# Transformer layer: differential and dilated-window attention, gated feed-forward, prompt and paged decode

A Trainium2 kernel in raw Bass, and a series of changes to it. Each change is traced through the code, then its result is given.

Five engine programs run side by side and are ordered only by semaphores. The sync engine loads weight chunks, cache pages and window states and issues DRAM-to-DRAM copies that shift the window states; ScalarE and GpSimd split each weight chunk into a high and a low part for the tensor engine. The prompt's projection and attention pieces (`main(p)`) are interleaved with 53 steps over paged and windowed keys and values, where values trail keys by `LAG`. PSUM areas such as `X` and `Y` are shared by many uses, numbered by `X_NO` and `Y_NO`, and handed back through `x_free` and `y_free`. After attention come the output projection, the gated feed-forward loops and the final stores, and the sync engine waits for its outstanding output DMAs before it ends.

## The inputs

The reference program's inputs, by name, type and shape:

~~~text
x_prompt: float32 [1, 512, 1024]
x_sample: float32 [8, 8, 1024]
cache_k_diff: float32 [1, 320, 128, 4, 128]
cache_v_diff: float32 [1, 320, 128, 4, 128]
page_table: int32 [8, 32]
state_k_win: float32 [1, 8, 2048, 8, 64]
state_v_win: float32 [1, 8, 2048, 8, 64]
norm_attn_g: float32 [1, 1024]
w_in: float32 [1, 1024, 3072]
lambda_q1: float32 [1, 64]
lambda_k1: float32 [1, 64]
lambda_q2: float32 [1, 64]
lambda_k2: float32 [1, 64]
subln_g: float32 [1, 128]
w_out: float32 [1, 1024, 1024]
norm_ffn_g: float32 [1, 1024]
w_gate: float32 [1, 1024, 2816]
w_up: float32 [1, 1024, 2816]
w_down: float32 [1, 2816, 1024]
norm_final_g: float32 [1024]
~~~

## The kernel

This version passes the check below. Parts that the changes do not touch are left out, as marked.

~~~python
import math
import numpy as np
import concourse.bass as bass
from concourse import mybir
F32 = mybir.dt.float32
F32R = mybir.dt.float32r
I32 = mybir.dt.int32
ALU = mybir.AluOpType
ACT = mybir.ActivationFunctionType
AX = mybir.AxisListType
ds = bass.ds
P = 128
D = 1024
KT = D // P
SEQ, DB, DT = 512, 8, 8
NS = DB * DT
NT = SEQ + NS
HALF = NT // 2
NBLK = 5
ROWS = [P, P, P, P, NS]
PAST, PAGE, NPAGES, NPOOL = 4096, 128, 32, 320
WBUF, QKVB = 2048, 512
FF = 2816
FT = FF // P
SCALE = 64 ** -0.5
LAMBDA_INIT = 0.8 - 0.6 * math.exp(-0.3 * 0)
EPS, SUB_EPS = 1e-6, 1e-5
NEG = -1e30
CW = 1408
DOWN_K = FT // 2
DIL = ((128, 1), (512, 4), (2048, 16))
WPAGES = 10
MINI_W = 2 * NS - 2 * DT
C_COS, C_SIN = 0, NT
C_WMASK = 2 * NT
C_DMASK = C_WMASK + SEQ
C_ID = C_DMASK + SEQ
C_LW = C_ID + P
C_MINI = C_LW + WPAGES * P
C_FLAGS = C_MINI + 2 * MINI_W
C_END = C_FLAGS + 3
def log_count(delta):
    delta = np.asarray(delta)
    n = sum(((delta >= 0) & (delta <= w) & (delta % d == 0)).astype(np.int64) for w, d in DIL)
    return np.where(n > 0, np.log(np.maximum(n, 1)) / SCALE, NEG).astype(np.float32)
# ... lines 46 to 70 left out
ITEMS = 2 * DB // 2
QUADS = [8] * 4 + [3] * 4
FIRST = [sum(QUADS[:it]) for it in range(ITEMS)]
KSLOTS = sum(QUADS)
LAG = 8
SLOTS = KSLOTS + LAG + 1
SCOLS = PAST + 2 * NS
WCOLS = WPAGES * P + NS
def item_of(q):
    it = max(i for i in range(ITEMS) if FIRST[i] <= q)
    return it, q - FIRST[it]
def pages_of(q):
    it, g = item_of(q)
    return 2 if it >= 4 and g == 2 else 4
def is_last(q):
    it, g = item_of(q)
    return g == QUADS[it] - 1
def has_k(t):
    return 0 <= t < KSLOTS
def has_v(t):
    return 0 <= t - LAG < KSLOTS
def col0(it, g):
    return 512 * g + (0 if it < 4 else WCOLS * ((it - 4) % 3))
def mini0(it):
    return PAST + NS * (it % 2) if it < 4 else col0(it, 0) + WPAGES * P
def chunk_cols(it, c):
    if it < 4:
        return (col0(it, 2 * c), 1024) if c < 4 else (mini0(it), NS)
    return (col0(it, 0), 1024) if c == 0 else (col0(it, 2), 256 + NS)
CHUNKS = [5] * 4 + [2] * 4
def den0(it):
    return 5 * (it % 2) if it < 4 else 10 + 2 * (it - 4)
def chunk_of(it, g):
    return g // 2
# ... lines 105 to 114 left out
TILES = 24
UNITS = KT * SEQ // P
ATTN = 8 * TILES + 2
PIECES = ATTN + 2 * (UNITS + 3)
PRE = 4
def kind_of(n):
    return n % 12 // 4
def tile_of(n):
    return 4 * (n // 12) + n % 4
def rope_no(n):
    return sum(kind_of(m) < 2 for m in range(n))
def tok_no(n):
    return sum(kind_of(m) > 0 for m in range(n))
GROUP_AT = {(9, 2): 0, (13, 2): 1, (21, 2): 2}
# ... lines 129 to 137 left out
def pieces(t, i):
    return range(upto(t, i - 1), upto(t, i))
# ... lines 140 to 147 left out
PAGE_NO = page_numbers()
# ... lines 149 to 182 left out
X_NO, Y_NO = x_order(), y_order()
EXP_NO = {what: k for k, what in enumerate(w for t in range(SLOTS) for i in range(8) for w in exps_at(t, i))}
def evacs_before(t):
    return t + sum(is_last(q) for q in range(t))
# ... lines 187 to 198 left out
LANDS = landings()
def half_end(t, h):
    return PAGE_NO[t, 4 * h + pages_of(t) - 1] + 1
def build(nc, ins, outs):
    from contextlib import ExitStack
    ctx = ExitStack()
    with ctx:
        cursor = [(nc.sbuf_base + 63) // 64 * 64]
        def region(nbytes):
            at = cursor[0]
            cursor[0] += nbytes
            return at
        def at(name, shape, offset, dt=F32):
            return nc.alloc_sbuf_tensor_at(name, shape, dt, offset=offset)
# ... lines 213 to 254 left out
        VR = region(16384)
# ... lines 256 to 259 left out
        SB = region(4 * SCOLS)
# ... lines 261 to 300 left out
        def psum(name, banks):
            return ctx.enter_context(nc.psum_tensor(name, [P, banks, 512], F32))
# ... lines 303 to 305 left out
        M = [main_ps[:, 0, :], main_ps[:, 1, :]]
        TB = [main_ps[:, 2, :], main_ps[:, 3, :]]
        X, Y = tr_ps[:, 0, :], tr_ps[:, 1, :]
        S, O = so_ps[:, 0, :], so_ps[:, 1, :]
        def sem(name):
            return ctx.enter_context(nc.semaphore(name))
# ... lines 312 to 323 left out
        rot_done, rope_cos, rope_sin, rope_done = sem("rot_done"), sem("rope_cos"), sem("rope_sin"), sem("rope_done")
        x_full, x_free, y_full, y_free = sem("x_full"), sem("x_free"), sem("y_full"), sem("y_free")
        k_stored = [sem("k_stored0"), sem("k_stored1")]
        ks_stored, v_stored = sem("ks_stored"), sem("v_stored")
# ... lines 328 to 343 left out
        pv_done = sem("pv_done")
        sub_sq_done, sub_rms, sub_rstd, sub_rstd2, sub_norm, mix_hi, mix_lo = (
            sem("sub_sq_done"), sem("sub_rms"), sem("sub_rstd"), sem("sub_rstd2"), sem("sub_norm"),
            sem("mix_hi"), sem("mix_lo"))
        sq_s_done, rms_s_done, rstd_s_done, norm_s_done = (
# ... lines 349 to 362 left out
        C_OUT, C_GU, C_DOWN, C_ALL = 24, 32, 32 + 2 * FT, 32 + 2 * FT + 16
        N_CONST = 8
        def norm_bank(blk, q):
            return (tr_ps[:, q], main_ps[:, q], main_ps[:, 2 + q])[blk % 3]
        block = ctx.enter_context(nc.Block())
        @block.sync
        def _(sp):
            consts = ins["consts"]
            def chunk(n, src):
                if n >= 2:
                    sp.wait_ge(w_lo_done, n - 1)
                sp.dma_start(w_raw[:, n % 2, :].rearrange("p (k c) -> p k c", c=P), src).then_inc(w_landed[n % 2], 16)
            view = w_in.rearrange("p k (s m c) -> p k s m c", s=2, m=3)
            def w_in_chunk(n):
                t = n % 4
                chunk(n, view[:, :, n // 12, kind_of(n), t * P:(t + 1) * P])
            COPIES = 4
            rows = (WBUF - DT) // COPIES
            def shift_window(name, b, q):
                src = ins["state_" + name].rearrange("l b r h d -> (l b) r (h d)")
                dst = outs[name + "_sample"].rearrange("l b r h d -> (l b) r (h d)")
                sp.dma_start(dst[ds(b, 1), q * rows:(q + 1) * rows, :], src[ds(b, 1), DT + q * rows:DT + (q + 1) * rows, :])\
                    .then_inc(copy_done, 16)
            shifts = [("k_win", b, q) for b in range(5) for q in range(COPIES)]
            x_rows = ins["x_prompt"].rearrange("o (b p) d -> p (o b) d", p=P)
            def load_x(blk):
                src = x_rows[:, blk, :] if blk < 4 else ins["x_sample"].rearrange("b t d -> (b t) d")
                sp.dma_start(x[0:ROWS[blk], blk, :], src).then_inc(x_in[blk], 16)
            for blk in range(NBLK):
                load_x(blk)
                if blk == 0:
                    sp.dma_start(g_rows[:, :], ins["norm_attn_g"].partition_broadcast(P)).then_inc(norm_in[0], 16)
                    sp.dma_start(ident[:, :], consts[:, C_ID:C_ID + P]).then_inc(norm_in[0], 16)
            w_in_chunk(0)
            w_in_chunk(1)
            sp.dma_start(rope_cs[:, :, :], consts[:, C_COS:C_COS + 2 * NT].rearrange("p (a n) -> p a n", a=2))\
                .then_inc(const_in, 16)
            sp.dma_start(small[:, 16:17], ins["subln_g"].rearrange("l p -> p l"),
                         allow_slow_non_contiguous=True).then_inc(const_in, 16)
# ... lines 402 to 406 left out
            def load_page(keys, q, i):
                it, g = item_of(q)
                h, k = divmod(i, 4)
                if k == 0 and g % 2 == 0:
                    first = (2 * it + h) * NPAGES + 4 * g
                    ids[keys, h] = nc.values_load_multi_w_load_instructions(
                        page_ids[0:1, first:first + 8], engines=[sp.engine], min_val=0, max_val=NPOOL - 1,
                        skip_runtime_bounds_check_because="page_table holds numbers of pages in the pool")[1]
                ring, landed, cache = (k_ring, k_landed, ck) if keys else (v_ring, v_landed, cv)
                page = ids[keys, h][4 * (g % 2) + k]
                sp.dma_start(ring[:, i, :], cache[ds(page, 1)].squeeze(0)).then_inc(landed[i], 16)
            def load_window(keys, q, h):
                it, g = item_of(q)
                b = 2 * (it - 4) + h
                ring, landed, state = (k_ring, k_landed, sk) if keys else (v_ring, v_landed, sv)
                if pages_of(q) == 4:
                    sp.dma_start(ring[:, 4 * h:4 * h + 4, :], state[b, :, 4 * g:4 * g + 4, :]).then_inc(landed[4 * h], 16)
                else:
                    for e in range(2):
                        sp.dma_start(ring[:, 4 * h + e, :],
                                     state[b, 96:P, 8 + 4 * e:12 + 4 * e, :].rearrange("p j c -> j p c"))\
                            .then_inc(landed[4 * h + e], 16)
            sp.wait_ge(const_in, 16 * N_CONST)
            for i in range(8):
                load_page(True, 0, i)
            def store_k(n):
                T = tile_of(n)
                sp.wait_ge(y_free, Y_NO["t", n] + 1)
                name = "k_diff_prompt" if T < 4 else "k_win_prompt"
                dst = outs[name].rearrange("l o (b p) h d -> p (l o b) (h d)", p=P)
                sp.dma_start(dst[:, :, (T % 4) * P:(T % 4 + 1) * P], k_stage[:, n % 2, :, :]).then_inc(k_stored[n % 2], 16)
            def store_group(g):
                s, keys = g // 2, g % 2 == 0
                sp.wait_ge(y_free, Y_NO["g", g] + 1)
                name, src, done = ("k", ks[:, :], ks_stored) if keys else ("v", v_s[:, s, :], v_stored)
                if s == 0:
                    sp.dma_start(outs[name + "_diff_sample"].rearrange("l b t h d -> (l b t) (h d)"), src).then_inc(done, 16)
                else:
                    dst = outs[name + "_win_sample"].rearrange("l b t h d -> (l b) t (h d)")
                    for b in range(DB):
                        sp.dma_start(dst[b, WBUF - DT:WBUF, :], src[b * DT:(b + 1) * DT, :]).then_inc(done, 16)
                if not keys:
                    dst = outs["v_diff_prompt" if s == 0 else "v_win_prompt"]
                    sp.dma_start(dst.rearrange("l o (b p) h d -> p (l o b) (h d)", p=P),
                                 v_tok[:, :, 512 * s:512 * s + 512]).then_inc(done, 16)
            def main(p):
                n, j = divmod(p, 8)
                if p < 8 * TILES:
                    if j == 0 and n + 2 < TILES:
                        w_in_chunk(n + 2)
                    if j == 7 and n and kind_of(n - 1) == 1:
                        store_k(n - 1)
                    if (n, j - 2) in GROUP_AT:
                        store_group(GROUP_AT[n, j - 2])
                    if (n, j) == (22, 4):
                        sp.wait_ge(w_lo_done, 23)
                        sp.dma_start(p_mask[:, :, :], consts[:, C_WMASK:C_WMASK + 2 * SEQ].rearrange("p (a n) -> p a n", a=2))\
                            .then_inc(mask_in, 16)
                if p == ATTN:
                    sp.wait_ge(w_lo_done, TILES)
                    sp.wait_ge(w_used, TILES)
                    sp.dma_start(lw[:, :], consts[:, C_LW:C_LW + WPAGES * P]).then_inc(lw_in, 16)
                if p == ATTN + 2:
                    store_group(3)
            for p in range(8 * PRE):
                main(p)
            sp.wait_ge(xn_t, NBLK)
            sp.wait_ge(sumsq_done, NBLK)
            for t in range(SLOTS):
                for i in range(8):
# ... lines 477 to 479 left out
                        load_page(True, t + 1, i)
                    elif has_k(t + 1) and k == 3:
                        sp.wait_ge(t_done, half_end(t, h))
                        load_window(True, t + 1, h)
                    for p in pieces(t, i):
                        main(p)
                    if has_v(t + 1) and k == 3:
                        q = t + 1 - LAG
                        if has_v(t):
                            sp.wait_ge(pv_half[h], q)
                        if item_of(q)[0] < 4:
                            for page in range(4):
                                load_page(False, q, 4 * h + page)
                        else:
                            load_window(False, q, h)
                    if t < LAG and i == 5:
                        shift_window(*shifts.pop(0))
                if t == KSLOTS:
                    sp.wait_ge(s_evac, KSLOTS + ITEMS)
                    sp.wait_ge(masked, UNITS)
                    for n in (24, 25):
                        sp.dma_start(c_raw[:, n % 2, 0:D].rearrange("p (k c) -> p k c", c=P),
                                     w_out[:, :, (n - 24) * P:(n - 23) * P]).then_inc(w_landed[n % 2], 16)
                if t == KSLOTS + 2:
                    sp.wait_ge(pv_done, UNITS)
                    sp.wait_ge(v_stored, 16 * (2 + DB + 1))
                    for blk in range(4):
                        load_x(blk)
            sp.wait_ge(pv_items, ITEMS)
            load_x(4)
            sp.dma_start(g_rows[:, :], ins["norm_ffn_g"].partition_broadcast(P)).then_inc(norm_in[1], 16)
            def c_chunk(n, j, cols, src):
                sp.wait_ge(w_lo_done, n - 1)
                sp.dma_start(c_raw[:, j, 0:cols * P].rearrange("p (k c) -> p k c", c=P), src).then_inc(w_landed[j], 16)
            for n in range(26, 32):
                c_chunk(n, n % 2, KT, w_out[:, :, (n - 24) * P:(n - 23) * P])
                for _ in range(2):
                    shift_window(*shifts.pop(0))
            sp.wait_ge(norm_s_done, 1)
            sp.dma_start(g_final[:, :], ins["norm_final_g"].partition_broadcast(P)).then_inc(norm_in[2], 16)
            def gate_up_chunks(t, copies):
                for j, w in enumerate((w_gate, w_up)):
                    c_chunk(t * 2 + (C_GU + j), j, KT, w[:, :, ds(t * P, P)])
                    shift_window(copies[0], copies[1], copies[2] + j)
            with sp.Fori(0, DB) as i:
                for half in range(2):
                    gate_up_chunks(i * 2 + half, ("v_win", i, 2 * half))
            with sp.Fori(0, DB - 5) as i:
                for half in range(2):
                    gate_up_chunks(i * 2 + (2 * DB + half), ("k_win", i + 5, 2 * half))
            with sp.Fori(0, KT) as m:
                c_chunk(m * 2 + C_DOWN, 0, DOWN_K, w_down[:, 0:DOWN_K, ds(m * P, P)])
                c_chunk(m * 2 + (C_DOWN + 1), 1, DOWN_K, w_down[:, DOWN_K:FT, ds(m * P, P)])
            yp = outs["y_prompt"].rearrange("o (b p) d -> p (o b) d", p=P)
            ys = outs["y_sample"].rearrange("b t d -> (b t) d")
            for blk in range(NBLK):
                sp.wait_ge(y_scaled, blk + 1)
                sp.dma_start(yp[:, blk, :] if blk < 4 else ys, x[0:ROWS[blk], blk, :]).then_inc(y_out, 16)
            sp.wait_ge(y_out, 16 * NBLK)
            sp.wait_ge(copy_done, 16 * 2 * DB * COPIES)
            sp.wait_ge(k_stored[0], 16 * 4)
            sp.wait_ge(k_stored[1], 16 * 4)
            sp.wait_ge(ks_stored, 16 * (1 + DB))
            sp.wait_ge(v_stored, 16 * (2 + DB + 1))
        @block.gpsimd
        def _(pool):
            def split(n):
                pool.wait_ge(w_hi_done, n + 1)
                nc.gpsimd.tensor_tensor(w_lo[:, n % 2, :], w_raw[:, n % 2, :],
                                        w_hi[:, n % 2, :].bitcast(F32), ALU.subtract).then_inc(w_lo_done, 1)
# ... lines 550 to 561 left out
            def main(p):
                n, j = divmod(p, 8)
                if p < 8 * TILES and j == 2 and n + 1 < TILES:
                    split(n + 1)
            nc.gpsimd.memset(ones[:, :], 1.0).then_inc(ones_set, 1)
            nc.gpsimd.memset(q_bd[:, :, :, :, :], 0.0).then_inc(qbd_zero, 1)
            split(0)
            for p in range(8 * PRE):
                main(p)
            pool.wait_ge(qbd_zero, 1)
            split_first = upto(0, 0)
            for p in range(8 * PRE, split_first):
                main(p)
            fetch_q(0)
# ... lines 576 to 583 left out
            for g in range(4):
                r = sub_r[g // 2][:, g % 2, :]
                pool.wait_ge(sub_rstd, 2 * g + 2)
                nc.gpsimd.tensor_tensor(r, r, oT[:, g, :], ALU.mult).then_inc(sub_rstd2, 1)
                pool.wait_ge(sub_rstd2, g + 1)
                nc.gpsimd.tensor_scalar(oT[:, g, :], r, g_sub8, None, ALU.mult).then_inc(sub_norm, 1)
            def c_split(n, j, width):
                pool.wait_ge(w_hi_done, n + 1)
                nc.gpsimd.tensor_tensor(c_lo[:, j, 0:width], c_raw[:, j, 0:width],
                                        c_hi[:, j, 0:width].bitcast(F32), ALU.subtract).then_inc(w_lo_done, 1)
            for n in range(24, 32):
                c_split(n, n % 2, D)
            with pool.Fori(C_GU // 2, C_DOWN // 2) as i:
                for j in range(2):
                    c_split(i * 2 + j, j, D)
            with pool.Fori(C_DOWN // 2, C_ALL // 2) as i:
                for j in range(2):
                    c_split(i * 2 + j, j, DOWN_K * P)
        @block.tensor
        def _(pe):
# ... lines 604 to 629 left out
            def turn_tokens(n):
                T = tile_of(n)
# ... lines 632 to 637 left out
                if Y_NO["t", n]:
                    pe.wait_ge(y_free, Y_NO["t", n])
                for blk in range(4):
                    last = nc.tensor.transpose(Y[:, blk * P:(blk + 1) * P], src[:, blk * P:(blk + 1) * P], ident[:, :])
                last.then_inc(y_full, 1)
            def turn_group(g):
# ... lines 644 to 646 left out
                else:
                    pe.wait_ge(vs_saved, 4 * s + 4)
                pe.wait_ge(y_free, Y_NO["g", g])
                for f in range(4):
                    src = kT[:, 4 * s + f, SEQ:NT] if keys else vT_s[:, 4 * s + f, :]
# ... lines 652 to 663 left out
                    last = nc.tensor.matmul(M[c][:, 0:n], qT[r, T, qb * P:(qb + 1) * P], kT[r, T, 0:n],
                                            start=True, stop=True)
                last.then_inc(scores_done, 1)
            def turn_weights(u, c):
                T, qb = divmod(u, 4)
                pe.wait_ge(weights, u + 1)
                pe.wait_ge(x_free, X_NO["w", u, c])
                for kb in range(qb + 1):
                    last = nc.tensor.transpose(X[:, kb * P:(kb + 1) * P], prob[:, u % 4, c, kb * P:(kb + 1) * P], ident[:, :])
                last.then_inc(x_full, 1)
            def weigh(u):
                T, qb = divmod(u, 4)
                pe.wait_ge(x_free, X_NO["w", u, 1 if T >= 4 else 0] + 1)
                if qb == 0:
                    pe.wait_ge(y_free, Y_NO["a", T])
                    if 1 <= T <= 4:
                        pe.wait_ge(sub_sq_done, T)
                cols = slice(qb * P, (qb + 1) * P)
                for c in range(2 if T >= 4 else 1):
                    for kb in range(qb + 1):
                        if T >= 4:
                            r = slice(64 * c, 64 * c + 64)
                            dst, w = Y[r, cols], v_tok[:, kb, T * P + 64 * c:T * P + 64 * c + 64]
                        else:
                            dst, w = Y[:, cols], v_tok[:, kb, T * P:(T + 1) * P]
                        last = nc.tensor.matmul(dst, w, probT[:, u % 2, c, kb * P:(kb + 1) * P],
                                                start=kb == 0, stop=kb == qb)
                last.then_inc(pv_done, 1)
            def sum_squares(g):
                pe.wait_ge(ones_set, 1)
                pe.wait_ge(sub_sq_done, g + 1)
                pe.wait_ge(x_free, X_NO["s", g])
                nc.tensor.matmul(X, ones[:, :], sub_sq[:, g % 2, :], start=True, stop=True).then_inc(x_full, 1)
            def main(p):
                n, j = divmod(p, 8)
                if p < 8 * TILES:
                    project(n, j)
                    if j == 5 and n and kind_of(n - 1):
                        turn_tokens(n - 1)
                    if (n, j) in GROUP_AT:
                        turn_group(GROUP_AT[n, j])
                elif p == 8 * TILES:
                    turn_tokens(TILES - 1)
                elif p < ATTN:
                    turn_group(3)
                else:
                    a, half = divmod(p - ATTN, 2)
                    u = a - 2
                    if half == 0 and a < UNITS:
                        scores(a)
                    if 0 <= u < UNITS and (half == 0 or u // 4 >= 4):
                        turn_weights(u, half)
                    if half == 1 and u >= 1:
                        weigh(u - 1)
                    if half == 1 and a in (9, 13, 17, 21):
                        sum_squares((a - 9) // 4)
            def turn_page(t, i):
# ... lines 721 to 753 left out
            def turn_probs(t):
                it, g = item_of(t - LAG)
                pe.wait_ge(exp_done, EXP_NO[it, chunk_of(it, g)] + 1)
                if X_NO["p", t]:
                    pe.wait_ge(x_free, X_NO["p", t])
                for k in range(pages_of(t - LAG)):
                    c = col0(it, g) + k * P
                    last = nc.tensor.transpose(X[:, k * P:(k + 1) * P], s_sb[:, c:c + P], ident[:, :])
                last.then_inc(x_full, 1)
            def turn_new_probs(t):
                it = item_of(t - LAG)[0]
                pe.wait_ge(exp_done, EXP_NO[it, CHUNKS[it] - 1] + 1)
                pe.wait_ge(x_free, X_NO["m", t])
                nc.tensor.transpose(X[0:NS, 0:P], s_sb[:, mini0(it):mini0(it) + NS], ident[:, :]).then_inc(x_full, 1)
# ... lines 768 to 782 left out
            def weigh_new_values(t):
                it = item_of(t - LAG)[0]
                s = it // 4
                pe.wait_ge(x_free, X_NO["m", t] + 1)
                pe.wait_ge(y_free, Y_NO["g", 2 * s + 1] + 1)
                for h in range(2):
                    for f in range(4):
# ... lines 790 to 792 left out
            def turn_output(it):
                pe.wait_ge(o_scaled, it + 1)
                pe.wait_ge(x_free, X_NO["o", it])
                nc.tensor.transpose(X[:, 0:P], o_row[:, :], ident[:, :]).then_inc(x_full, 1)
# ... lines 797 to 841 left out
            def tok_transposes(src, m_done):
                for blk in range(NBLK):
                    r = ROWS[blk]
                    dst = tr_ps[0:r, 0, blk * P:(blk + 1) * P] if blk < 4 else tr_ps[0:r, 1, 0:P]
                    last = nc.tensor.transpose(dst, src[:, blk * P:blk * P + r], ident[:, :])
                last.then_inc(m_done, 1)
            def turn_back(e, j, first=False):
                pe.wait_ge(e_copied, e + 1)
                if not first:
                    pe.wait_ge(e_added, e)
                tok_transposes(y_feat[:, j, :], e_t)
            def out_tile(m, j):
                if m >= 2:
                    pe.wait_ge(e_copied, m - 1)
                product(m + C_OUT, j, h2_hi, h2_lo, KT, j)
            pe.wait_ge(masked, UNITS)
            pe.wait_ge(mix_lo, KT + 1)
            out_tile(0, 0)
            pe.wait_ge(kt_act, sum(pages_of(q) for q in range(KSLOTS)))
            pe.wait_ge(kt_dve, sum(pages_of(q) for q in range(KSLOTS)))
            out_tile(1, 1)
            pe.wait_ge(x_free, len(X_NO))
            pe.wait_ge(y_free, len(Y_NO))
            turn_back(0, 0, True)
            for m in range(2, KT):
# ... lines 867 to 873 left out
            def gate_up(t, first=False):
                if not first:
                    pe.wait_ge(gate_done, t)
                product(t * 2 + C_GU, 0, h2_hi, h2_lo, KT, 0)
                if not first:
                    pe.wait_ge(act_done, t)
                product(t * 2 + (C_GU + 1), 1, h2_hi, h2_lo, KT, 1)
# ... lines 881 to 883 left out
            def down_tile(m, j, first=False):
                if first:
                    pe.wait_ge(gate_done, FT)
                    pe.wait_ge(alo_done, DOWN_K)
                else:
                    pe.wait_ge(e_copied, m + (KT - 1))
                product(m * 2 + C_DOWN, 0, a_hi, a_lo, DOWN_K, j, stop=False)
                if first:
                    pe.wait_ge(alo_done, FT)
                product(m * 2 + (C_DOWN + 1), 1, a_hi, a_lo, DOWN_K, j, start=False, k0=DOWN_K)
            down_tile(0, 0, True)
# ... lines 895 to 903 left out
        def _(act):
            def norm_stats(u, blk):
                r = ROWS[blk]
                nc.scalar.activation(sq_junk[0:r, u % 2, :], x[0:r, blk, :], ACT.Square,
                                     accum_out=ss[0:r, u:u + 1]).then_inc(sumsq_done, 1)
            def norm_root(u, blk):
                r = ROWS[blk]
                act.wait_ge(meansq_done, u + 1)
                nc.scalar.activation(rms[0:r, u:u + 1], ms[0:r, u:u + 1], ACT.Sqrt).then_inc(rms_done, 1)
            def norm_hi(u, blk, h):
                r = ROWS[blk]
                act.wait_ge(xn_t, u + 1)
                for q in range(2):
                    nc.scalar.activation(h[:, 4 * q:4 * q + 4, blk * P:blk * P + r],
                                         norm_bank(blk, q).rearrange("p (k c) -> p k c", k=4)[:, :, 0:r], ACT.Copy)\
                        .then_inc(hhi_done, 1)
            def split_hi(n):
                act.wait_ge(w_landed[n % 2], 16 * (n // 2) + 16)
                if n >= 2:
                    act.wait_ge(w_used, n - 1)
                    act.wait_ge(w_lo_done, n - 1)
                nc.scalar.activation(w_hi[:, n % 2, :], w_raw[:, n % 2, :], ACT.Copy).then_inc(w_hi_done, 1)
            def copy_tile(n, c):
                act.wait_ge(w_used if c else m_half, n + 1)
# ... lines 928 to 932 left out
                if c and kind_of(n) == 2:
                    nc.scalar.activation(vT_s[:, tile_of(n), :], M[1][:, SEQ - HALF:HALF], ACT.Copy).then_inc(vs_saved, 1)
                nc.scalar.activation(feat[:, n % 2, c * HALF:(c + 1) * HALF], M[c][:, 0:HALF], ACT.Copy).then_inc(feat_copied, 1)
            def rotate_halves(n, q0):
                act.wait_ge(feat_copied, 2 * n + 2)
                if q0 == 0 and n >= 2 and rope_no(n - 1):
                    act.wait_ge(rope_done, rope_no(n - 1))
                for q in (q0, q0 + 1):
                    s = slice(32 * q, 32 * q + 32)
                    d = slice(32 * (q ^ 1), 32 * (q ^ 1) + 32)
                    last = nc.scalar.activation(rot[d, n % 2, :], feat[s, n % 2, :], ACT.Copy)
                last.then_inc(rot_done, 1)
            def evac_tokens(n):
                T = tile_of(n)
# ... lines 947 to 952 left out
                else:
                    dst = v_tok[:, 0:4, T * P:(T + 1) * P]
                nc.scalar.activation(dst, src, ACT.Copy).then_inc(y_free, 1)
            def evac_group(g):
                act.wait_ge(y_full, Y_NO["g", g] + 1)
                if g == 2:
                    act.wait_ge(ks_stored, 16)
                dst = ks[:, :] if g % 2 == 0 else v_s[:, g // 2, :]
                nc.scalar.activation(dst, Y[0:NS, :], ACT.Copy).then_inc(y_free, 1)
            def expo(u):
                n = (u % 4 + 1) * P
# ... lines 964 to 966 left out
                    last = nc.scalar.activation(prob[:, u % 4, c, 0:n], prob[:, u % 4, c, 0:n], ACT.Exp,
                                                bias=pneg[:, k:k + 1], scale=SCALE, accum_out=pden[:, k:k + 1])
                last.then_inc(probs, 1)
            def evac_weights(u, c):
                n = (u % 4 + 1) * P
                act.wait_ge(x_full, X_NO["w", u, c] + 1)
                if u >= 2:
                    act.wait_ge(pv_done, u - 1)
                nc.scalar.activation(probT[:, u % 2, c, 0:n], X[:, 0:n], ACT.Copy).then_inc(x_free, 1)
            def evac_out(T):
                act.wait_ge(pv_done, 4 * T + 4)
                if T < 4:
                    if T >= 2:
                        act.wait_ge(x_full, X_NO["s", T - 2] + 1)
                    nc.scalar.activation(sub_sq[:, T % 2, :], Y, ACT.Square).then_inc(sub_sq_done, 1)
                nc.scalar.activation(oT[:, T, :], Y, ACT.Copy).then_inc(y_free, 1)
            def main(p):
                n, j = divmod(p, 8)
                if p < 8 * TILES:
                    if j in (0, 1) and n and kind_of(n - 1) < 2:
                        rotate_halves(n - 1, 2 * j)
                    if j == 2 and n + 1 < TILES:
                        split_hi(n + 1)
                    if j == 3:
                        copy_tile(n, 0)
                    if j == 5 and n and kind_of(n - 1):
                        evac_tokens(n - 1)
                    if (n, j) in GROUP_AT:
                        evac_group(GROUP_AT[n, j])
                    if j == 7:
                        copy_tile(n, 1)
                elif p == 8 * TILES:
                    evac_tokens(TILES - 1)
                elif p < ATTN:
                    evac_group(3)
                else:
                    a, half = divmod(p - ATTN, 2)
                    u = a - 2
                    if 0 <= u < UNITS and (half == 0 or u // 4 >= 4):
                        evac_weights(u, half)
                    if half == 0 and a < UNITS:
                        expo(a)
                    if half == 1 and u >= 1 and (u - 1) % 4 == 3:
                        evac_out((u - 1) // 4)
            def evac_page(t, i):
# ... lines 1012 to 1017 left out
                k = i % 4
                nc.scalar.activation(kt_sb[:, :, k * P:(k + 1) * P], TB[0].rearrange("p (f c) -> p f c", f=4), ACT.Copy)\
                    .then_inc(kt_act, 1)
            def evac_probs(t):
                q = t - LAG
                act.wait_ge(x_full, X_NO["p", t] + 1)
                if q >= 2:
                    act.wait_ge(pv_half[1], q - 1)
                n = pages_of(q)
                nc.scalar.activation(pt_sb[:, t % 2, 0:n, :], X[:, 0:n * P].rearrange("p (k c) -> p k c", c=P), ACT.Copy)\
                    .then_inc(x_free, 1)
            def evac_new_probs(t):
                it = item_of(t - LAG)[0]
                act.wait_ge(x_full, X_NO["m", t] + 1)
                if it:
                    act.wait_ge(pv_items, it)
                nc.scalar.activation(ptm[:, :], X[0:NS, 0:P], ACT.Copy).then_inc(x_free, 1)
            def exps(it, c):
                act.wait_ge(bias_done, it + 1)
# ... lines 1037 to 1054 left out
            nc.scalar.activation(lam_exp, lam_sum, ACT.Exp).then_inc(lam_e, 1)
            for p in range(8 * PRE):
                main(p)
            for t in range(SLOTS):
                for i in range(8):
                    if i == 2 and has_v(t):
                        evac_probs(t)
                    if i == 5 and has_v(t) and is_last(t - LAG):
                        evac_new_probs(t)
                    if has_k(t) and i % 4 < pages_of(t) and PAGE_NO[t, i] % 2 == 0:
# ... lines 1065 to 1069 left out
                    if t in (KSLOTS, KSLOTS + 1) and i == 1:
                        r = sub_r[t - KSLOTS]
                        act.wait_ge(x_free, X_NO["s", 2 * (t - KSLOTS) + 1] + 1)
                        nc.scalar.activation(r[:, :, :], r[:, :, :], ACT.Sqrt).then_inc(sub_rms, 1)
                    if (t, i) == (KSLOTS + 1, 3):
# ... lines 1075 to 1079 left out
                    if t in (KSLOTS + 4, KSLOTS + 5) and i % 2 == 0:
# ... lines 1081 to 1085 left out
                        if g < 4:
                            act.wait_ge(sub_norm, g + 1)
                        nc.scalar.activation(h2_hi[:, g, 0:SEQ], oT[:, g, :], ACT.Copy).then_inc(mix_hi, 1)
            def c_split_hi(n, j, half, width=D):
                act.wait_ge(w_landed[j], half * 16 + 16)
                act.wait_ge(w_used, n - 1)
                act.wait_ge(w_lo_done, n - 1)
                nc.scalar.activation(c_hi[:, j, 0:width], c_raw[:, j, 0:width], ACT.Copy).then_inc(w_hi_done, 1)
            act.wait_ge(pv_done, UNITS)
            act.wait_ge(s_evac, KSLOTS + ITEMS)
            c_split_hi(24, 0, 12)
            c_split_hi(25, 1, 12)
            act.wait_ge(o_written, ITEMS)
            act.wait_ge(norm_s_done, 1)
            nc.scalar.activation(h2_hi[:, :, SEQ:NT], oT_s[:, :, :], ACT.Copy).then_inc(mix_hi, 1)
            def copy_e(e, j, chunks, first=False):
                act.wait_ge(w_used, chunks)
                if not first:
                    act.wait_ge(e_t, e - 1)
                nc.scalar.activation(y_feat[:, j, :].rearrange("p (c n) -> p c n", c=2), main_ps[:, 2 * j:2 * j + 2, 0:HALF],
                                     ACT.Copy).then_inc(e_copied, 1)
            act.wait_ge(pv_items, ITEMS)
            for e in range(KT):
# ... lines 1109 to 1120 left out
            def sigmoid(t, j, first=False):
                act.wait_ge(w_used, t * 2 + (C_GU + 1))
                if not first:
                    act.wait_ge(act_done, t - 1)
                nc.scalar.activation(ffn_tmp[:, j, :].rearrange("p (c n) -> p c n", c=2), main_ps[:, 0:2, 0:HALF],
                                     ACT.Sigmoid).then_inc(sig_done, 1)
            def act_high(t, j):
                act.wait_ge(act_done, t + 1)
                nc.scalar.activation(a_hi[:, ds(t, 1), :].squeeze(1), ffn_tmp[:, 2 + j, :], ACT.Copy).then_inc(ahi_done, 1)
            def gate_turn(t, j, first=False, width=D):
                c_split_hi(t * 2 + (C_GU + 2), 0, t + (C_GU // 2 + 1), width)
                sigmoid(t, j, first)
                c_split_hi(t * 2 + (C_GU + 3), 1, t + (C_GU // 2 + 1), width)
                act_high(t, j)
# ... lines 1135 to 1140 left out
            gate_turn(FT - 1, 1, width=DOWN_K * P)
            act.wait_ge(alo_done, FT)
            def down_turn(m, j, last=False):
                if not last:
                    for c in range(2):
                        c_split_hi(m * 2 + (C_DOWN + 2 + c), c, m + (C_DOWN // 2 + 1), DOWN_K * P)
                copy_e(m + KT, j, m * 2 + (C_DOWN + 2))
# ... lines 1148 to 1165 left out
        def _(dve):
            V = nc.vector
            def norm_mean(u, blk):
                r = ROWS[blk]
                dve.wait_ge(sumsq_done, u + 1)
                V.tensor_scalar(ms[0:r, u:u + 1], ss[0:r, u:u + 1], 1.0 / D, EPS, ALU.mult, ALU.add).then_inc(meansq_done, 1)
            def norm_rstd(u, blk):
                r = ROWS[blk]
                dve.wait_ge(rms_done, u + 1)
                V.reciprocal(rstd[0:r, u:u + 1], rms[0:r, u:u + 1]).then_inc(rstd_done, 1)
                dve.wait_ge(rstd_done, u + 1)
            def norm_rows(u, blk):
                r = ROWS[blk]
                norm_rstd(u, blk)
                if blk >= 2:
                    dve.wait_ge(xn_t, u - 1)
                V.scalar_tensor_tensor(out=xn[0:r, u % 2, :], in0=x[0:r, blk, :], scalar=rstd[0:r, u:u + 1],
                                       in1=g_rows[0:r, :], op0=ALU.mult, op1=ALU.mult).then_inc(xn_done, 1)
# ... lines 1184 to 1199 left out
            def rope(n):
                T = tile_of(n)
# ... lines 1202 to 1210 left out
            def mask_max(u):
# ... lines 1212 to 1224 left out
                k = 2 * (u % 4)
                V.tensor_scalar(pneg[:, k:k + 2], pmx[:, k:k + 2], -SCALE, None, ALU.mult).then_inc(neg_max, 1)
            def normalise(u):
                n = (u % 4 + 1) * P
# ... lines 1229 to 1243 left out
            def head_mean(g):
                dve.wait_ge(x_full, X_NO["s", g] + 1)
                V.tensor_scalar(sub_r[g // 2][:, g % 2, :], X, 1.0 / P, SUB_EPS, ALU.mult, ALU.add).then_inc(x_free, 1)
            def main(p):
                n, j = divmod(p, 8)
                if p < 8 * TILES:
                    if j == 2 and n and kind_of(n - 1) < 2:
                        rope(n - 1)
                elif p >= ATTN:
                    a, half = divmod(p - ATTN, 2)
                    if half == 0 and a < UNITS:
                        mask_max(a)
                    if half == 1 and 1 <= a <= UNITS:
                        normalise(a - 1)
                    if half == 1 and a in (9, 13, 17, 21):
                        head_mean((a - 9) // 4)
# ... lines 1260 to 1291 left out
            def find_bias(it):
                dve.wait_ge(s_evac, FIRST[it] + QUADS[it] + it + 1)
                V.tensor_reduce(row_max, g_max[:, 0 if it < 4 else 5:9], AX.X, ALU.max).then_inc(row_max_done, 1)
                dve.wait_ge(row_max_done, it + 1)
                V.tensor_scalar(s_bias[:, it:it + 1], row_max, -SCALE, None, ALU.mult).then_inc(bias_done, 1)
            def scale_output(it):
                c0, n = den0(it), CHUNKS[it]
# ... lines 1299 to 1305 left out
                else:
                    V.tensor_scalar(s_fac, flags[:, 1:3], s_rden, None, ALU.mult).then_inc(fac_done, 1)
                dve.wait_ge(fac_done, it + 1)
                dve.wait_ge(pv_items, it + 1)
                V.tensor_scalar(o_row[:, :], O[:, 0:P], s_fac[:, 0:1], None, ALU.mult).then_inc(o_first, 1)
                dve.wait_ge(o_first, it + 1)
                V.scalar_tensor_tensor(out=o_row[:, :], in0=O[:, P:2 * P], scalar=s_fac[:, 1:2], in1=o_row[:, :],
# ... lines 1313 to 1333 left out
            V.tensor_reduce(lam_sum, lam_prod[:, :, :], AX.X, ALU.add).then_inc(lam_step, 1)
            V.tensor_scalar(g_sub8, g_sub, 1.0 - LAMBDA_INIT, None, ALU.mult).then_inc(lam_step, 1)
            dve.wait_ge(lam_e, 1)
            V.tensor_scalar(lam, lam_exp[:, 0:1], lam_exp[:, 1:2], LAMBDA_INIT, ALU.subtract, ALU.add).then_inc(lam_step, 1)
# ... lines 1338 to 1346 left out
            for t in range(SLOTS):
                for i in range(8):
# ... lines 1349 to 1362 left out
                    if t in (KSLOTS, KSLOTS + 1) and i in (2, 3, 5, 6):
                        w = (2, 3, 5, 6).index(i)
                        r = sub_r[t - KSLOTS][:, w // 2, w % 2 * (SEQ // 2):w % 2 * (SEQ // 2) + SEQ // 2]
                        dve.wait_ge(sub_rms, t - KSLOTS + 1)
                        V.reciprocal(r, r).then_inc(sub_rstd, 1)
                    if (t, i) == (KSLOTS + 1, 7):
# ... lines 1369 to 1385 left out
            def two(ap):
                return ap.rearrange("p (c n) -> p c n", c=2)
            def residual(e, m):
                dve.wait_ge(e_t, e + 1)
                V.tensor_tensor(x[:, 0:4, ds(m * P, P)], x[:, 0:4, ds(m * P, P)],
                                tr_ps[:, 0, :].rearrange("p (b c) -> p b c", b=4), ALU.add)
                V.tensor_tensor(x[0:NS, 4:5, ds(m * P, P)], x[0:NS, 4:5, ds(m * P, P)], tr_ps[0:NS, 1:2, 0:P], ALU.add)\
                    .then_inc(e_added, 1)
# ... lines 1394 to 1427 left out
_INS = ["x_prompt", "x_sample", "cache_k_diff", "cache_v_diff", "page_table", "state_k_win", "state_v_win",
        "norm_attn_g", "w_in", "lambda_q1", "lambda_k1", "lambda_q2", "lambda_k2", "subln_g", "w_out",
        "norm_ffn_g", "w_gate", "w_up", "w_down", "norm_final_g"]
_OUTS = [("y_prompt", (1, 512, 1024)), ("y_sample", (8, 8, 1024)),
# ... lines 1432 to 1435 left out
def kernel(**inputs):
# ... lines 1437 to 1443 left out
    for name, a in arrays.items():
        ins[name[3:]] = nc.dram_tensor(name, a.shape, mybir.dt.from_np(a.dtype), kind="ExternalInput").ap()
    for name, shape in _OUTS:
        outs[name] = nc.dram_tensor(f"out_{name}", shape, F32, kind="ExternalOutput").ap()
# ... lines 1448 to 1451 left out
~~~

## The check

Each version is built for the chip and then run in the instruction-level simulator with its race detector on. The run must end, and the outputs must be finite and agree with the reference within bounds. A version can fail by a data race (a PSUM bank conflict among them), a semaphore race, a deadlock, NaN or inf, wrong values, a read of memory that it has not written, or a refusal by the build. The simulator fills memory that was never written with NaN and refuses most reads of bytes that still belong to an earlier tile.

## Change 1, to the kernel above

~~~diff
--- before.py
+++ after.py
@@ -676,8 +676,6 @@
                 pe.wait_ge(x_free, X_NO["w", u, 1 if T >= 4 else 0] + 1)
                 if qb == 0:
                     pe.wait_ge(y_free, Y_NO["a", T])
-                    if 1 <= T <= 4:
-                        pe.wait_ge(sub_sq_done, T)
                 cols = slice(qb * P, (qb + 1) * P)
                 for c in range(2 if T >= 4 else 1):
                     for kb in range(qb + 1):
~~~

The change removes from `weigh` the wait on `sub_sq_done` that the tensor engine made before the first block of head groups 1 to 4. Two things are to be checked: whether the `y_free` wait alone orders the new matmuls into `Y` after both reads of `Y` in `evac_out`, and whether `sum_squares` still reads each half of `sub_sq` only after its `Square` has finished.

`evac_out(T)` reads `Y` twice for T below 4: `nc.scalar.activation(sub_sq[:, T % 2, :], Y, ACT.Square)`, then `nc.scalar.activation(oT[:, T, :], Y, ACT.Copy).then_inc(y_free, 1)`. Before attention, `evac_tokens` has raised `y_free` for the 16 tiles with `kind_of(n)` above 0 and `evac_group` for 4 groups, 20 in all. The copy of group T-1 is therefore increment 20 + T, which `pe.wait_ge(y_free, Y_NO["a", T])` asks for. The Trainium skill, "PSUM — Partial Sum Buffer", states that ScalarE's queue is strict FIFO, so the copy streams the same 512 columns behind the square. Its increment means that both reads of `Y` are over.

`sum_squares(g)` makes its own `pe.wait_ge(sub_sq_done, g + 1)`. `evac_out` increments that semaphore once per T from 0 to 3, so count g + 1 is the `Square` of group g. A half is rewritten for T = 2 and 3 only after `act.wait_ge(x_full, X_NO["s", T - 2] + 1)`, raised by the matmul that read it. Neither line rests on the removed wait.

Verdict: it passes the check.

Result: the version passed the check.

## Change 2, to the kernel above

~~~diff
--- before.py
+++ after.py
@@ -383,7 +383,7 @@
                 dst = outs[name + "_sample"].rearrange("l b r h d -> (l b) r (h d)")
                 sp.dma_start(dst[ds(b, 1), q * rows:(q + 1) * rows, :], src[ds(b, 1), DT + q * rows:DT + (q + 1) * rows, :])\
                     .then_inc(copy_done, 16)
-            shifts = [("k_win", b, q) for b in range(5) for q in range(COPIES)]
+            shifts = [("k_win", b, q) for b in range(DB) for q in range(COPIES)]
             x_rows = ins["x_prompt"].rearrange("o (b p) d -> p (o b) d", p=P)
             def load_x(blk):
                 src = x_rows[:, blk, :] if blk < 4 else ins["x_sample"].rearrange("b t d -> (b t) d")
@@ -492,7 +492,9 @@
                                 load_page(False, q, 4 * h + page)
                         else:
                             load_window(False, q, h)
-                    if t < LAG and i == 5:
+                    if t >= KSLOTS and k == 1 and shifts:
+                        shift_window(*shifts.pop(0))
+                    if t >= KSLOTS and k == 2 and shifts:
                         shift_window(*shifts.pop(0))
                 if t == KSLOTS:
                     sp.wait_ge(s_evac, KSLOTS + ITEMS)
@@ -513,7 +515,7 @@
                 sp.dma_start(c_raw[:, j, 0:cols * P].rearrange("p (k c) -> p k c", c=P), src).then_inc(w_landed[j], 16)
             for n in range(26, 32):
                 c_chunk(n, n % 2, KT, w_out[:, :, (n - 24) * P:(n - 23) * P])
-                for _ in range(2):
+                if shifts:
                     shift_window(*shifts.pop(0))
             sp.wait_ge(norm_s_done, 1)
             sp.dma_start(g_final[:, :], ins["norm_final_g"].partition_broadcast(P)).then_inc(norm_in[2], 16)
~~~

The change lists all `DB` samples in `shifts`, moves their copies from the first `LAG` steps to steps from `KSLOTS` on, and issues at most one per late `w_out` chunk. Two things are to be checked: whether the final `copy_done` wait covers every copy issued, and whether `k_win_sample` rows of samples 5 to 7 stay correct with the unchanged `k_win` `Fori` copies.

`shifts` now has 8 × 4 = 32 entries. Steps 44 to 52 offer two guarded pops in each of two halves, 36 in all, so the list is empty after t = 51. The `v_win` loop issues 32 copies and the `k_win` loop 3 × 4 = 12: 76 copies, 1216 counts against the wait's 1024. The wait is met but falls 12 copies short. The down chunks cover these: `c_chunk` 91 waits for `w_lo_done` 90, so chunks 76 to 89, issued behind every copy, have landed. The Trainium skill, "DMA: Bandwidth & Descriptors", says that a completion increment lands only after every earlier write of its SDMA engine, and a 128-partition transfer uses all 16. Every copy has therefore landed.

Samples 5 to 7 are entries 20 to 31, issued at t = 49 to 51, and the `k_win` loop writes them again. Chunk 64, ahead of the loop's first copy, waits for `w_lo_done` 63, so chunks 26 to 62 landed in between and order the two writes. Both take the same rows of the input `state_k_win`, so the second stores equal bytes.

Verdict: it passes the check.

Result: the version passed the check.

## Change 3, on top of change 2

~~~diff
--- before.py
+++ after.py
@@ -429,6 +429,8 @@
             sp.wait_ge(const_in, 16 * N_CONST)
             for i in range(8):
                 load_page(True, 0, i)
+            for _ in range(4):
+                shift_window(*shifts.pop(0))
             def store_k(n):
                 T = tile_of(n)
                 sp.wait_ge(y_free, Y_NO["t", n] + 1)
@@ -454,6 +456,8 @@
                 if p < 8 * TILES:
                     if j == 0 and n + 2 < TILES:
                         w_in_chunk(n + 2)
+                    if j == 1 and n < PRE or j == 5 and n < PRE:
+                        shift_window(*shifts.pop(0))
                     if j == 7 and n and kind_of(n - 1) == 1:
                         store_k(n - 1)
                     if (n, j - 2) in GROUP_AT:
@@ -519,16 +523,18 @@
                     shift_window(*shifts.pop(0))
             sp.wait_ge(norm_s_done, 1)
             sp.dma_start(g_final[:, :], ins["norm_final_g"].partition_broadcast(P)).then_inc(norm_in[2], 16)
-            def gate_up_chunks(t, copies):
+            while shifts:
+                shift_window(*shifts.pop(0))
+            def gate_up_chunks(t, copies=None):
                 for j, w in enumerate((w_gate, w_up)):
                     c_chunk(t * 2 + (C_GU + j), j, KT, w[:, :, ds(t * P, P)])
-                    shift_window(copies[0], copies[1], copies[2] + j)
+                    if copies:
+                        shift_window("v_win", copies[0], copies[1] + j)
             with sp.Fori(0, DB) as i:
                 for half in range(2):
-                    gate_up_chunks(i * 2 + half, ("v_win", i, 2 * half))
-            with sp.Fori(0, DB - 5) as i:
-                for half in range(2):
-                    gate_up_chunks(i * 2 + (2 * DB + half), ("k_win", i + 5, 2 * half))
+                    gate_up_chunks(i * 2 + half, (i, 2 * half))
+            with sp.Fori(2 * DB, FT) as t:
+                gate_up_chunks(t)
             with sp.Fori(0, KT) as m:
                 c_chunk(m * 2 + C_DOWN, 0, DOWN_K, w_down[:, 0:DOWN_K, ds(m * P, P)])
                 c_chunk(m * 2 + (C_DOWN + 1), 1, DOWN_K, w_down[:, DOWN_K:FT, ds(m * P, P)])
@@ -678,8 +684,6 @@
                 pe.wait_ge(x_free, X_NO["w", u, 1 if T >= 4 else 0] + 1)
                 if qb == 0:
                     pe.wait_ge(y_free, Y_NO["a", T])
-                    if 1 <= T <= 4:
-                        pe.wait_ge(sub_sq_done, T)
                 cols = slice(qb * P, (qb + 1) * P)
                 for c in range(2 if T >= 4 else 1):
                     for kb in range(qb + 1):
~~~

The change issues twelve `shifts` copies early, drains leftovers before the gate loops, replaces the `k_win` loop with a copy-free `Fori(2 * DB, FT)`, and drops the `sub_sq_done` wait in `weigh`. Two things are to be checked: whether the copies issued add up to the final `copy_done` wait, and whether `y_free` alone keeps `weigh` from overwriting `Y` before `evac_out` has read it.

`shifts` holds 32 entries. Four are popped after the first `load_page` calls and eight in `main`, at j = 1 and 5 for n = 0 to 3. The guarded pops from t = 44 on, four per step, take the other 20 by t = 48, so the later guard and `while shifts` find nothing. The `v_win` loop adds 8 × 2 × 2 = 32. That makes 64 copies, each row range once, and 64 × 16 = 1024 is exactly what the wait asks for. `Fori(2 * DB, FT)` runs t = 16 to 21 with `copies=None` and loads chunks 64 to 75, so the chunk numbering has no gap before `C_DOWN` = 76.

`y_free` stands at 20 when attention starts: 16 from `evac_tokens` and 4 from `evac_group`. For T from 1 to 4, `Y_NO["a", T]` is 20 + T, reached by the `Copy` that ends `evac_out(T - 1)`. The `Square` is issued before it, and the Trainium skill ("PSUM — Partial Sum Buffer") calls ScalarE's queue strict FIFO, so both have read `Y` before `weigh` overwrites it. `sum_squares` keeps its own `sub_sq_done` wait.

Verdict: it passes the check.

Result: the version passed the check.

## Change 4, on top of change 3

~~~diff
--- before.py
+++ after.py
@@ -684,6 +684,8 @@
                 pe.wait_ge(x_free, X_NO["w", u, 1 if T >= 4 else 0] + 1)
                 if qb == 0:
                     pe.wait_ge(y_free, Y_NO["a", T])
+                    if 1 <= T <= 4:
+                        pe.wait_ge(sub_sq_done, T)
                 cols = slice(qb * P, (qb + 1) * P)
                 for c in range(2 if T >= 4 else 1):
                     for kb in range(qb + 1):
~~~

The change adds to `weigh` a tensor-engine wait for `sub_sq_done` to reach `T` before the first block of head groups 1 to 4. Two things are to be checked: whether `evac_out` can always raise `sub_sq_done` to `T` without needing tensor-engine work queued behind this wait, and whether the count `T` stands for the `Square` of the group that last used `Y`.

Group T's first block is `weigh(4 * T)`, which the tensor engine reaches at a = 4T + 3, half 1. Count T of `sub_sq_done` comes from `evac_out(T - 1)`, which waits for `pv_done` 4T. That count is raised by `weigh(4 * T - 1)` at a = 4T + 2, ahead of the new wait. For T = 3 and 4 the square also waits for `x_full` from `sum_squares(T - 3)`, issued at a = 4T - 3, earlier again; that call itself asks for count T - 2 of `sub_sq_done`. Moreover, `pe.wait_ge(y_free, Y_NO["a", T])` directly above already requires the `Copy` of the same `evac_out(T - 1)`, which ScalarE issues after the `Square`. The new wait needs nothing queued behind it.

`sub_sq_done` gets one increment per `evac_out(T)` with T from 0 to 3, in that order, four in all. Increment T therefore belongs to group T - 1, the last user of `Y` before group T. `if 1 <= T <= 4` asks for counts 1 to 4 and never for a fifth. Groups 5 to 7 follow groups that make no `Square` and do not make this wait.

Verdict: it passes the check.

Result: the version passed the check.

## Change 5, on top of change 3

~~~diff
--- before.py
+++ after.py
@@ -684,6 +684,8 @@
                 pe.wait_ge(x_free, X_NO["w", u, 1 if T >= 4 else 0] + 1)
                 if qb == 0:
                     pe.wait_ge(y_free, Y_NO["a", T])
+                    if 1 <= T <= 4:
+                        pe.wait_ge(sub_sq_done, T)
                 cols = slice(qb * P, (qb + 1) * P)
                 for c in range(2 if T >= 4 else 1):
                     for kb in range(qb + 1):
@@ -985,7 +987,6 @@
                     if T >= 2:
                         act.wait_ge(x_full, X_NO["s", T - 2] + 1)
                     nc.scalar.activation(sub_sq[:, T % 2, :], Y, ACT.Square).then_inc(sub_sq_done, 1)
-                nc.scalar.activation(oT[:, T, :], Y, ACT.Copy).then_inc(y_free, 1)
             def main(p):
                 n, j = divmod(p, 8)
                 if p < 8 * TILES:
~~~

The change adds a `sub_sq_done` wait to `weigh` for head groups 1 to 4 and deletes the activation in `evac_out` that copies `Y` to `oT` and increments `y_free`. Two things are to be checked: whether `y_free` still reaches every count that `Y_NO` and `len(Y_NO)` ask for, and whether `oT[:, T, :]` is written before its readers use it.

Before attention, `y_free` is raised 16 times by `evac_tokens`, for tiles with `kind_of(n)` above 0, and 4 times by `evac_group`: 20. The deleted `Copy` gave the eight further increments, one per T. `weigh(0)` asks for `Y_NO["a", 0]` = 20 and passes. `weigh(4)`, at a = 7, half 1, asks for `Y_NO["a", 1]` = 21.

By then `evac_out(0)` has only its `Square`, which raises `sub_sq_done` and leaves `y_free` at 20. The tensor engine stops at the `y_free` wait, ahead of the new `sub_sq_done` wait. Everything after it in program order stays unissued: `scores(8)`, so `scores_done` stays at 8 for VectorE, and the page transposes whose `t_done` the sync engine needs in `sp.wait_ge(t_done, half_end(t, h))`. ScalarE's remaining program holds no increment that could supply count 21, so no engine can release the tensor engine.

The other place is a second fault. GpSimd multiplies by `oT[:, g, :]` and ScalarE copies `oT` into `h2_hi`, yet the line that stored `Y` there is gone. Both readers come later, so the stop is met first.

Verdict: it deadlocks.

Result: the version deadlocked.

~~~text
DeadlockException: Deadlock detected!
simulate(): machine quiescent with 5 timeline(s) still parked — deadlock:
  The program has branches, so an instruction said to be still to come may never run.
  Core 0: PE is stuck at I-9518 (EventSemaphore, just before kernel.py:697): y_free (Sem137) is 20 and must be >= 21. Everything found on this core that adds to it has run; ACT I-13571 (Activation, kernel.py:969) is the last in program order.
  Core 0: PL is stuck at I-4594 (EventSemaphore, just before kernel.py:567): scored (Sem165) is 33 and must be >= 35. PE I-9545 (Matmult, kernel.py:759) would add 1, but comes 22 instructions after I-9518, where PE is stuck; 10 more instructions would add to it.
[cut]
~~~

## Change 6, on top of change 3

~~~diff
--- before.py
+++ after.py
@@ -429,8 +429,6 @@
             sp.wait_ge(const_in, 16 * N_CONST)
             for i in range(8):
                 load_page(True, 0, i)
-            for _ in range(4):
-                shift_window(*shifts.pop(0))
             def store_k(n):
                 T = tile_of(n)
                 sp.wait_ge(y_free, Y_NO["t", n] + 1)
@@ -496,9 +494,7 @@
                                 load_page(False, q, 4 * h + page)
                         else:
                             load_window(False, q, h)
-                    if t >= KSLOTS and k == 1 and shifts:
-                        shift_window(*shifts.pop(0))
-                    if t >= KSLOTS and k == 2 and shifts:
+                    if t < LAG and i == 5:
                         shift_window(*shifts.pop(0))
                 if t == KSLOTS:
                     sp.wait_ge(s_evac, KSLOTS + ITEMS)
@@ -519,7 +515,7 @@
                 sp.dma_start(c_raw[:, j, 0:cols * P].rearrange("p (k c) -> p k c", c=P), src).then_inc(w_landed[j], 16)
             for n in range(26, 32):
                 c_chunk(n, n % 2, KT, w_out[:, :, (n - 24) * P:(n - 23) * P])
-                if shifts:
+                for _ in range(2):
                     shift_window(*shifts.pop(0))
             sp.wait_ge(norm_s_done, 1)
             sp.dma_start(g_final[:, :], ins["norm_final_g"].partition_broadcast(P)).then_inc(norm_in[2], 16)
@@ -684,6 +680,8 @@
                 pe.wait_ge(x_free, X_NO["w", u, 1 if T >= 4 else 0] + 1)
                 if qb == 0:
                     pe.wait_ge(y_free, Y_NO["a", T])
+                    if 1 <= T <= 4:
+                        pe.wait_ge(sub_sq_done, T)
                 cols = slice(qb * P, (qb + 1) * P)
                 for c in range(2 if T >= 4 else 1):
                     for kb in range(qb + 1):
~~~

The change drops four early copies, moves the late `shifts` copies to the first `LAG` steps, issues two per late `w_out` chunk, and adds a `sub_sq_done` wait to `weigh`. Two things are to be checked: whether every `shifts.pop(0)` finds an entry and all 32 are issued once, and whether `evac_out` can raise `sub_sq_done` to `T` without work queued behind that wait.

`shifts` starts with 32 entries. `main` pops 8, at j = 1 and j = 5 for n = 0 to 3, all inside `for p in range(8 * PRE)`. `if t < LAG and i == 5` pops 8 more, one per step 0 to 7. The six `w_out` chunks 26 to 31 pop two each, 12. These 28 unguarded pops never meet an empty list, and `while shifts` takes the last 4. With 8 × 2 × 2 = 32 copies from the `v_win` loop there are 64, and 64 × 16 = 1024 meets the final wait, with every row range issued once.

The new wait stands in `weigh(4 * T)`, reached at a = 4T + 3, half 1. Count T is the `Square` in `evac_out(T - 1)`, which needs `pv_done` 4T from `weigh(4 * T - 1)` at a = 4T + 2. For T = 3 and 4 it also needs `sum_squares(T - 3)`, issued at a = 4T - 3. Both come earlier in the tensor engine's program. The four groups T = 0 to 3 give four increments, so counts 1 to 4 all exist. The `y_free` wait directly above already needs the `Copy` of the same `evac_out(T - 1)`, which ScalarE issues after the `Square`, so no circle forms.

Verdict: it passes the check.

Result: the version passed the check.
